# A change to a kernel

A Trainium2 kernel in Tile. Each change is traced through the code before it is run; then its result is given, and at the end why.

## The inputs

From the reference program:

~~~python
D_MODEL = 1024
BATCH = 1
SEQ = 4096
DEPTH = 1
DEC_BATCH = 1
DEC_SEQ = 32
PAST_LEN = 4096
CHUNK = 64
WINDOW = 128
D_MIX = D_MODEL
ATTN_WIDTH = D_MIX // 2
GLA_WIDTH = D_MIX - ATTN_WIDTH
HEAD_DIM = 64
N_HEADS = ATTN_WIDTH // HEAD_DIM
N_KV_HEADS = 2
GQA_GROUP = N_HEADS // N_KV_HEADS
ROT_DIM = HEAD_DIM // 4
ROPE_THETA = 500000.0
GLA_HEADS = 4
GLA_DV = GLA_WIDTH // GLA_HEADS
GLA_DK = GLA_DV // 2
GLA_RANK = 16
GATE_TAU = 16.0
NORM_EPS = 1e-6
IN_SIZES = (N_HEADS * HEAD_DIM, N_KV_HEADS * HEAD_DIM, N_KV_HEADS * HEAD_DIM, ATTN_WIDTH,
            GLA_HEADS * GLA_DK, GLA_HEADS * GLA_DK, GLA_WIDTH, GLA_WIDTH, GLA_RANK)
D_IN = sum(IN_SIZES)
kernel_name = 'hymba_swa_sink_gla_streaming_step'
_drawn_inputs = setup_inputs
def setup_inputs(seed: int = 0) -> dict:
    key = jax.random.key(seed)
    ks = jax.random.split(key, 13)
    nrm = jax.random.normal
    f32 = jnp.float32
    return {
        'x_prompt': nrm(ks[0], (BATCH, SEQ, D_MODEL), f32),
        'x_sample': nrm(ks[1], (DEC_BATCH, DEC_SEQ, D_MODEL), f32),
        'cache_k': nrm(ks[2], (DEPTH, DEC_BATCH, WINDOW, N_KV_HEADS, HEAD_DIM), f32),
        'cache_v': nrm(ks[3], (DEPTH, DEC_BATCH, WINDOW, N_KV_HEADS, HEAD_DIM), f32),
        'state_gla': 0.5 * nrm(ks[4], (DEPTH, DEC_BATCH, GLA_HEADS, GLA_DK, GLA_DV), f32),
        'norm_pre_w': 1.0 + 0.01 * nrm(ks[5], (DEPTH, D_MODEL), f32),
        'w_in': nrm(ks[6], (DEPTH, D_MODEL, D_IN), f32) * (D_MODEL ** -0.5),
        'attn_sinks': 0.5 * nrm(ks[7], (DEPTH, N_HEADS), f32),
        'w_gk_up': nrm(ks[8], (DEPTH, GLA_RANK, GLA_HEADS * GLA_DK), f32) * (GLA_RANK ** -0.5),
        'b_gk': 0.1 * nrm(ks[9], (DEPTH, GLA_HEADS * GLA_DK), f32),
        'gla_norm_w': 1.0 + 0.01 * nrm(ks[10], (DEPTH, GLA_DV), f32),
        'w_out': nrm(ks[11], (DEPTH, D_MIX, D_MODEL), f32) * (D_MIX ** -0.5),
        'norm_post_w': 1.0 + 0.01 * nrm(ks[12], (DEPTH, D_MODEL), f32),
    }
def setup_inputs(seed=0):
    import zlib
    import numpy as np
    out = dict(_drawn_inputs(seed))
    spreads = {}
    factors = {'norm_pre_w': 3.659,
     'attn_sinks': 64.0,
     'gla_norm_w': 38.265,
     'norm_post_w': 46.317,
     'cache_k': 8.0,
     'cache_v': 8.0,
     'state_gla': 3.75}
    for name, (base, spread) in spreads.items():
        noise = np.random.default_rng([zlib.crc32(name.encode()), seed]).standard_normal(out[name].shape)
        drawn = base * np.exp(spread * noise) if base else spread * noise
        out[name] = __import__('jax').numpy.asarray(drawn.astype(out[name].dtype))
    for name, factor in factors.items():
        out[name] = (out[name] * factor).astype(out[name].dtype)
    return out
~~~

## The kernel

This version passes the check below. Parts that the changes do not touch are left out, as marked.

~~~python
from contextlib import ExitStack
import concourse.bass as bass
import concourse.tile as tile
from concourse import mybir
from concourse.masks import make_identity
from concourse._compat import with_exitstack
F32 = mybir.dt.float32
BF16 = mybir.dt.bfloat16
U8 = mybir.dt.uint8
F32R = mybir.dt.float32r
I32 = mybir.dt.int32
AF = mybir.ActivationFunctionType
ALU = mybir.AluOpType
AX = mybir.AxisListType
PSUM = bass.MemoryType.PSUM
DRAM = bass.MemoryType.DRAM
P = 128
D = 1024
KC = D // P
SEQ = 4096
# ... lines 21 to 27 stand in the diff
@with_exitstack
def hybrid_kernel(
    ctx: ExitStack,
    tc: tile.TileContext,
    x: bass.AP,
    xT: bass.AP,
    w_in: bass.AP,
    w_out: bass.AP,
    npre: bass.AP,
    npost: bass.AP,
    gnw: bass.AP,
    bgk: bass.AP,
    wup: bass.AP,
    sinks: bass.AP,
    ckT: bass.AP,
    cv: bass.AP,
    state: bass.AP,
# ... lines 45 to 51 stand in the diff
    nsp: bass.AP,
    nks: bass.AP,
    nvs: bass.AP,
    nss: bass.AP,
):
    nc = tc.nc
    T = SEQ + NS
    NBLK = SEQ // TB
    LAST = NBLK - 1
    SB = NBLK // 2
    XB = TB + NS
    wp = ctx.enter_context(tc.tile_pool(name="wp", bufs=1))
    cp = ctx.enter_context(tc.tile_pool(name="cp", bufs=1))
    xp = ctx.enter_context(tc.tile_pool(name="xp", bufs=6))
    sp = ctx.enter_context(tc.tile_pool(name="sp", bufs=3))
    wk = ctx.enter_context(tc.tile_pool(name="wk", bufs=1))
    dp = ctx.enter_context(tc.tile_pool(name="dp", bufs=1, space=DRAM))
    pm = ctx.enter_context(tc.tile_pool(name="pm", bufs=4, space=PSUM))
    pc = ctx.enter_context(tc.tile_pool(name="pc", bufs=4, space=PSUM))
    mixg_d = dp.tile([512, T], F32, name="mixg_d")
    mixa_d = dp.tile([512, T], F32, name="mixa_d")
    rs_d = dp.tile([T, 1], F32, name="rs_d")
    BUFS = {"A": (2048, 6), "B": (2048, 6), "C": (2048, 6), "D": (2048, 6), "E": (4096, 3), "F": (1024, 10)}
    def tl(tag, shape, name, dt=F32):
        n = 2 if dt == BF16 else 4
        for d_ in shape[1:]:
            n *= d_
        assert n <= BUFS[tag][0], (name, n)
        return wk.tile(shape, dt, name=name, tag=tag, bufs=BUFS[tag][1])
    def mm_bank(name):
        return pm.tile([P, 512], F32, name=name, tag="mm")
    def ch_bank(name):
        return pc.tile([P, 512], F32, name=name, tag="ch")
    nc.scalar.preload_act_table_set("natural_log_exp_and_others")
    npre_sb = cp.tile([P, KC], F32, name="npre_sb")
    nc.sync.dma_start(npre_sb, npre)
    def rsqrt_mean(out, ssum, n, width, tag):
        rows, n_ = ssum.shape
        w_ = sp.tile([P, 4, width], F32, name=f"w_{tag}", tag=f"rw{width}", bufs=2)
        v, l, r0, q = [w_[:rows, j, :n_] for j in range(4)]
        nc.vector.tensor_scalar(v, ssum, 1.0 / n, EPS, op0=ALU.mult, op1=ALU.add)
        nc.scalar.activation(l, v, AF.Ln)
        nc.scalar.activation(r0, l, AF.Exp, scale=-0.5)
        nc.vector.tensor_tensor(q, r0, r0, op=ALU.mult)
        nc.vector.tensor_tensor(q, q, v, op=ALU.mult)
        nc.vector.tensor_scalar(q, q, -0.5, 1.5, op0=ALU.mult, op1=ALU.add)
        nc.vector.tensor_tensor(out, r0, q, op=ALU.mult)
    def split(hi, lo, src, eng=None):
        nc.scalar.activation(hi, src, AF.Copy)
        (eng or nc.vector).tensor_tensor(lo, src, hi.bitcast(F32), op=ALU.subtract)
    def split_w(hi, lo, st, scale):
        nc.scalar.activation(hi, st, AF.Copy, scale=scale)
        nc.vector.scalar_tensor_tensor(lo, st, scale, hi.bitcast(F32), op0=ALU.mult, op1=ALU.subtract)
    def stage():
        return xp.tile([P, 2 * XB], F32, name="xst", tag="xst", bufs=3)
    def wa_tiles(pre):
        return [[wp.tile([P, 512], F32R, name=f"{pre}a{k}{s}", tag=f"wa{k}{s}") for s in "hl"] for k in range(KC)]
    def wb_tiles(pre):
        return [[wp.tile([P, 768], F32R, name=f"{pre}b{k}{s}", tag=f"wb{k}{s}") for s in "hl"] for k in range(KC)]
    def load_x(blk, pre, srcs):
        nt = XB if (blk == SB and pre != "o") else TB
        t0 = blk * TB
        hs, ls = [], []
        for h in range(KC // 2):
            st = stage()[:, : 2 * nt].rearrange("p (c t) -> p c t", t=nt)
            src = srcs[h // 2][h % 2 * 2 * P : (h % 2 * 2 + 2) * P].rearrange("(c p) t -> p c t", p=P)
            nc.sync.dma_start(st[:, :, :TB], src[:, :, t0 : t0 + TB])
            if nt == XB:
                nc.sync.dma_start(st[:, :, TB:], src[:, :, SEQ:T])
            hi = xp.tile([P, 2, XB], F32R, name=f"{pre}xh", tag="xh")
            lo = xp.tile([P, 2, XB], F32R, name=f"{pre}xl", tag="xl")
            split(hi[:, :, :nt], lo[:, :, :nt], st, nc.gpsimd)
# ... lines 124 to 126 left out
    def stack_tile(pre):
        t_ = tl("E", [P, KC, P], f"{pre}stk", F32R)
        nc.gpsimd.memset(t_.bitcast(F32), 0.0)
        return t_
    def stack_sample(pre, hs, ls):
        t_ = stack_tile(pre)
        for k in range(KC):
            nc.gpsimd.tensor_copy(t_[:, k, 0:NS], hs[k][:, TB:XB].bitcast(F32))
            nc.gpsimd.tensor_copy(t_[:, k, NS : 2 * NS], ls[k][:, TB:XB].bitcast(F32))
        return t_
    def load_stack(pre, srcs):
        t_ = stack_tile(pre)
        for h in range(2):
            st = stage()[:, : 4 * NS].rearrange("p (c t) -> p c t", t=NS)
            nc.sync.dma_start(st, srcs[h][:, SEQ:T].rearrange("(c p) t -> p c t", p=P))
            ks = slice(4 * h, 4 * h + 4)
            split(t_[:, ks, 0:NS], t_[:, ks, NS : 2 * NS], st)
        return t_
    def proj_T(ps, w_of, hs, ls, n):
# ... lines 146 to 151 left out
    def proj_N(pss, w_of, passes_of):
        for k in range(KC):
            passes = passes_of(k)
            cols = 0
            for i, (a, hl) in enumerate(passes):
                for g, ps in enumerate(pss):
                    nc.tensor.matmul(ps, a, w_of(k, hl, g), start=(k == 0 and i == 0),
                                     stop=(k == KC - 1 and i == len(passes) - 1))
                    cols += ps.shape[1]
            yield cols / 2.4
    def tile_passes(hs, ls, t):
        ts_ = slice(t * P, t * P + P)
        return lambda k: ((hs[k][:, ts_], 0), (hs[k][:, ts_], 1), (ls[k][:, ts_], 0))
    def stack_passes(stk):
        return lambda k: ((stk[:, k], 0), (stk[:, k], 1))
    def unstack(outs):
        zs = []
        for o_ in outs:
            wd = o_.shape[1]
# ... lines 171 to 178 left out
    G = {}
    def gla_consts():
        ident = cp.tile([P, P], F32, name="ident")
# ... lines 182 to 204 left out
        for t_ in gts + bd + sbd:
            nc.gpsimd.memset(t_.bitcast(F32), 0.0)
        for t_ in ats:
# ... lines 208 to 212 left out
        G.update(ident=ident, gnw=gnw_sb, bgk=bgk_sb, msk=msk, rst=rst, wu=wu, gts=gts, ats=ats, bd=bd, sbd=sbd, p=Sp, s=Ss, nb=0, nt=0)
# ... lines 214 to 219 left out
        G.update(wa=wa)
    def gla_weights_b():
        wb = wb_tiles("g")
        wc = [wp.tile([P, KC, 272], F32R, name=f"gc{s}", tag=f"wc{s}") for s in "hl"]
# ... lines 224 to 233 left out
        G.update(wb=wb, wc=wc)
    def load_gla(blk):
# ... lines 236 to 238 left out
        for key, t0, n in [("p", blk * TB, TB)] + ([("s", SEQ, NS)] if blk == SB else []):
            ntl, pt = max(1, n // P), min(n, P)
# ... lines 241 to 249 left out
            R = xp.tile([P, min(n, TB)], F32, name="R" + key, tag="R" + key, bufs=1)
# ... lines 251 to 255 left out
    def gla_proj(blk, loaded):
        hs, ls, rss = loaded
        last = blk == SB
        wa, wb, wc = G["wa"], G["wb"], G["wc"]
        keys = [("p", blk * TB, TB)] + ([("s", SEQ, NS)] if last else [])
        cs = []
        for (key, t0, n), (rs, R) in zip(keys, rss):
# ... lines 263 to 273 left out
        for j, nm in ((0, "q"), (1, "k")):
            sc = 0.125 if j == 0 else 1.0
            ps = None
            for c2 in range(2):
                cc = (2 * j + c2) * P
                w_of = lambda k: (wa[k][0][:, cc : cc + P], wa[k][1][:, cc : cc + P])
                if last:
                    ps = mm_bank("psb")
# ... lines 282 to 285 left out
                        nc.vector.scalar_tensor_tensor(qk_tile(c, nm)[:, c2, :n], ps[:, off : off + n], sc, c["R"][:, :n], op0=ALU.mult, op1=ALU.mult)
                        off += n
                else:
                    ps = mm_bank("psb") if ps is None else ps
# ... lines 290 to 298 left out
    def gla_proj_s(blk, loaded):
# ... lines 300 to 302 left out
    def gla_proj_n(c, passes_of):
        wb, wc = G["wb"], G["wc"]
        if True:
            pt = min(c["n"], P)
            c["gl"] = []
            for i in range(max(1, c["n"] // P)):
                pss = [mm_bank("psn") for _ in range(3)]
# ... lines 310 to 333 left out
    def gla_chain(c):
        key, t0, n, qf, kf = c["key"], c["t0"], c["n"], c["q"], c["k"]
        ident, bgk_sb = G["ident"], G["bgk"]
        ntl, pt = max(1, n // P), min(n, P)
# ... lines 338 to 355 left out
        nc.scalar.activation(ta, ta, AF.Exp, scale=-1.0)
        nc.scalar.activation(ta, ta, AF.Ln, bias=1.0)
# ... lines 358 to 370 left out
        nc.scalar.activation(tb, ta, AF.Exp, scale=1.0 / 16)
        nc.scalar.activation(ta, ta, AF.Exp, scale=-1.0 / 16)
        nc.scalar.activation(fm, cm, AF.Exp, scale=1.0 / 16)
# ... lines 374 to 385 left out
        def scores(i):
            tw = slice(i * P, i * P + P)
            at = G["ats"][G["nt"] % 2]
            G["nt"] += 1
            for d_, s_ in zip(bd, (qh, ql)):
                for e_ in range(2):
                    r_ = slice(64 * e_, 64 * e_ + 64)
# ... lines 393 to 401 left out
            kn = tl("F", [P, 256], "kn")
# ... lines 403 to 406 left out
        def outputs(i, at, kn):
            tw = slice(i * P, i * P + P)
            vf, sg = c["v"][i], c["g"][i]
            Sm = tl("F", [P, 2, P], "Sm")
            nc.vector.tensor_tensor(Sm, G[key], fm[:, :, i].unsqueeze(2).to_broadcast([P, 2, P]), op=ALU.mult)
            for e_ in range(2):
                r_ = slice(64 * e_, 64 * e_ + 64)
                split(sbd[0][r_, :, e_, :], sbd[1][r_, :, e_, :], Sm[r_])
            pu = ch_bank("pu")[:, :256].rearrange("p (a e) -> p a e", a=2)
            for h in range(4):
                p_, b_ = h // 2, 64 * (h % 2)
                nc.tensor.matmul(pu[b_ : b_ + 64, p_, :], kn[:, h * 64 : (h + 1) * 64], vf[:, h * P : (h + 1) * P], start=True, stop=True)
            Sn = tl("F", [P, 2, P], "Sn")
            nc.vector.tensor_tensor(Sn, pu, Sm, op=ALU.add)
            nc.vector.tensor_tensor(Sn, Sn, el[:, :, i].unsqueeze(2).to_broadcast([P, 2, P]), op=ALU.mult)
            G[key] = Sn
            po = ch_bank("po")
            for p_ in range(2):
                for e_ in range(2):
                    h = 2 * p_ + e_
                    nc.tensor.matmul(po[:, h * P : (h + 1) * P], at[:, h, :], vf[:, h * P : (h + 1) * P], start=(e_ == 0), stop=False)
                for n_, (a_, b_) in enumerate(((qh, sbd[0]), (qh, sbd[1]), (ql, sbd[0]))):
                    nc.tensor.matmul(po[:, 256 * p_ : 256 * p_ + 256], a_[:, p_, tw], b_[:, p_], start=False, stop=(n_ == 2))
            og = tl("A", [P, 512], "og")[:pt]
            nc.scalar.activation(og, po[:pt], AF.Square)
            s4 = sp.tile([P, 4], F32, name="s4", tag="s4", bufs=2)[:pt]
            nc.vector.tensor_reduce(s4, og.rearrange("p (h e) -> p h e", h=4), axis=AX.X, op=ALU.add)
            rh = sp.tile([P, 4], F32, name="rh", tag="rh", bufs=2)[:pt]
            rsqrt_mean(rh, s4, P, 4, "h")
            for h in range(4):
                hs_ = slice(h * P, (h + 1) * P)
                nc.vector.scalar_tensor_tensor(og[:, hs_], po[:pt, hs_], rh[:, h : h + 1], sg[:, hs_], op0=ALU.mult, op1=ALU.mult)
            return og
        mx = tl("E", [P, 4, TB], "mxg")
        def mixT(i, og):
            px = ch_bank("px").rearrange("p (h t) -> p h t", t=P)
            for h in range(4):
                nc.tensor.transpose(px[:, h, :pt], og[:, h * P : (h + 1) * P], ident[:pt, :pt])
            nc.scalar.copy(mx[:, :, i * P : i * P + pt], px[:, :, :pt])
        yield 13000
        a0 = scores(0)
        yield 2500
        if ntl == 2:
            a1 = scores(1)
            yield 1300
        o0 = outputs(0, *a0)
        yield 2600
        if ntl == 2:
            o1 = outputs(1, *a1)
        yield 2600
        mixT(0, o0)
        yield 2600
        if ntl == 2:
            mixT(1, o1)
        nc.sync.dma_start(mixg_d[:, t0 : t0 + n].rearrange("(c p) t -> p c t", p=P), mx[:, :, :n])
        if key == "s":
            nc.sync.dma_start(nss, G["s"])
        elif c["blk"] == LAST:
            nc.sync.dma_start(nsp, G["p"])
    A = {}
    shuf = [(i + 8) % 16 if i < 16 else i for i in range(32)]
    def attn_weights_a():
        wa = wa_tiles("a")
        for k in range(KC):
            st = stage()[:, :512]
            nc.sync.dma_start(st, w_in[k * P : (k + 1) * P, 768:1280])
            split_w(wa[k][0], wa[k][1], st, npre_sb[:, k : k + 1])
        A.update(wa=wa)
    def attn_weights_b():
        wb = wb_tiles("a")
        for k in range(KC):
            for a_, b_ in ((512, 768), (0, 512)):
# ... lines 479 to 493 stand in the diff
            h0 = kb[64 * g : 64 * g + 64, g, 0, off : off + n]
            oth = 64 - 64 * g
            nc.scalar.activation(h0, src, AF.Copy)
# ... lines 497 to 507 stand in the diff
        hs, ls = loaded
        last = blk == SB
        t0 = blk * TB
        wa, wb = A["wa"], A["wb"]
        cs = [dict(key="p", t0=t0, n=TB, off=0, blk=blk, q=[])]
        if last:
            cs.append(dict(key="s", t0=SEQ, n=NS, off=TB, blk=blk, q=[]))
        for c in cs:
            n = c["n"]
            smp = c["key"] == "s"
            small = lambda nm, w_: sp.tile([P, w_], F32, name=nm, tag="s" + nm, bufs=1) if smp else tl("F", [P, TB], nm)
            c["R"], c["RC"], c["RS"] = [small(nm, NS)[:, :n] for nm in ("Ra", "RC", "RS")]
            row_scale(c["t0"], n, c["R"])
            nc.sync.dma_start(c["RC"], cosT[:, c["t0"] : c["t0"] + n])
            nc.sync.dma_start(c["RS"], sinT[:, c["t0"] : c["t0"] + n])
            nc.gpsimd.tensor_tensor(c["RC"], c["RC"], c["R"], op=ALU.mult)
            nc.gpsimd.tensor_tensor(c["RS"], c["RS"], c["R"], op=ALU.mult)
            c["sg"] = small("sg", 4 * NS).rearrange("p (c t) -> p c t", t=NS) if smp else tl("E", [P, 4, TB], "sgT")
        def rot(src, c):
            m, n = src.shape[1], c["n"]
            if n < P:
                raw, sw = [sp.tile([P, 1, NS], F32, name=nm + "s", tag=nm + "s", bufs=2) for nm in ("raw", "sw")]
            else:
                raw, sw = [tl("C", [P, 2, TB], nm)[:, :m, :n] for nm in ("raw", "sw")]
            nc.scalar.copy(raw, src)
            nc.vector.stream_shuffle(sw, raw, shuf)
            nc.gpsimd.tensor_tensor(sw, sw, c["RS"].unsqueeze(1).to_broadcast([P, m, n]), op=ALU.mult)
            nc.vector.tensor_tensor(raw, raw, c["RC"].unsqueeze(1).to_broadcast([P, m, n]), op=ALU.mult)
            nc.vector.tensor_tensor(raw, raw, sw, op=ALU.add)
            return raw
        def use_k(src, c):
            n = c["n"]
            kr = rot(src, c)[:, 0]
            c["kr"] = kr
            kb = wp.tile([P, 2, 2, P + TB], F32R, name="kb", tag="wch" if blk % 2 == (0 if c["key"] == "p" else 1) else "wcl")
            if c["key"] == "s":
# ... lines 544 to 575 stand in the diff
                m, n = src.shape[1], c["n"]
                jj = j
                xa = c["sg"][:, jj : jj + m, :n]
                nc.vector.tensor_tensor(xa, src, c["R"].unsqueeze(1).to_broadcast([P, m, n]), op=ALU.mult)
                e = sp.tile([P, 1, NS], F32, name="eas", tag="raws", bufs=2) if n < P else tl("C", [P, 2, TB], "ea")[:, :m, :n]
                nc.scalar.activation(e, xa, AF.Exp, scale=-1.0)
                nc.scalar.activation(e, e, AF.Ln, bias=1.0)
                nc.scalar.activation(e, e, AF.Exp, scale=-1.0)
                nc.gpsimd.tensor_tensor(xa, xa, e, op=ALU.mult)
            return use
        kvs = [(wb, 512, use_k), (wb, 640, use_v)]
        qs = [(wb, j * P, use_q) for j in range(4)]
        gs = [(wa, j * P, use_g(j)) for j in range(4)]
        pairs = [gs[:2], gs[2:], kvs, qs[:2], qs[2:]] if blk == 0 else [kvs, gs[:2], gs[2:], qs[:2], qs[2:]]
        for pair in pairs:
            if last:
                for w, cc, use in pair:
                    ps = mm_bank("psa")
                    yield from proj_T(ps[:, :XB], lambda k: (w[k][0][:, cc : cc + P], w[k][1][:, cc : cc + P]), hs, ls, XB)
                    for c in cs:
                        use(ps[:, c["off"] : c["off"] + c["n"]].unsqueeze(1), c)
            else:
                ps = mm_bank("psa").rearrange("p (c t) -> p c t", t=TB)
                for j, (w, cc, use) in enumerate(pair):
                    yield from proj_T(ps[:, j], lambda k: (w[k][0][:, cc : cc + P], w[k][1][:, cc : cc + P]), hs, ls, TB)
                if pair is kvs:
                    use_k(ps[:, 0:1], cs[0])
                    use_v(ps[:, 1:2], cs[0])
                else:
                    pair[0][2](ps, cs[0])
# ... lines 606 to 703 stand in the diff
        def store():
            nc.sync.dma_start(mixa_d[:, t0 : t0 + n].rearrange("(c p) t -> p c t", p=P), sgT[:, :, :n])
        units = [(i, g) for i in range(ntl) for g in range(2)]
        return [(scores, transp, values, i, g, store if (i, g) == units[-1] else None, vtransp if g == 0 else None) for i, g in units]
    pipe = []
    def attn_chain(c):
        U = 26400 / 22.5
        first = True
        for unit in (attn_units(c) if c is not None else [None, None]):
            if first and c is not None:
                yield 2 * U
            if unit is not None and unit[6] is not None:
                unit[6](unit[3])
            if unit is not None:
                pipe.append([unit, unit[0](unit[3], unit[4])])
            yield (1 if first and c is not None else 2) * U
            first = False
            if len(pipe) > (2 if unit is not None else 0) and len(pipe[0]) == 3:
                (_, _, val, i, g, store, _), _, pts = pipe.pop(0)
                val(i, g, pts)
                if store is not None:
                    store()
            yield U
            if len(pipe) > (1 if unit is not None else 0) and len(pipe[0 if unit is None else -2]) == 2:
                q = pipe[0 if unit is None else -2]
                q.append(q[0][1](q[0][3], q[0][4], q[1]))
            yield 2 * U
    O = {}
    def out_weights(half):
        if half == 0:
            ones_c = cp.tile([P, 1], F32, name="ones_c")
            nc.vector.memset(ones_c, 1.0)
            O.update(ones=ones_c, w=[None, None])
        O["w"][half] = (wa_tiles, wb_tiles)[half]("o")
        if True:
            for k in range(KC):
                st = stage()[:, :512]
                nc.sync.dma_start(st, w_out[k * P : (k + 1) * P, 512 * half : 512 * half + 512])
                d_ = O["w"][half][k]
                split_w(d_[0][:, :512], d_[1][:, :512], st, G["gnw"] if k >= 4 else O["ones"])
        if half == 1:
            npw = wp.tile([P, D], F32, name="npw", tag="wch")
            nc.sync.dma_start(npw, npost.to_broadcast([P, D]))
            O.update(npw=npw)
    def load_out(blk):
        if blk == NBLK:
            return load_stack("o", (mixa_d, mixg_d))
        return load_x(blk, "o", (mixa_d, mixg_d))
    def out_proj(blk, loaded):
        w, npw = O["w"], O["npw"]
# ... lines 754 to 768 stand in the diff
            if smp:
                pss = unstack(pss)
            s2 = sp.tile([P, 2], F32, name="s2", tag="s2", bufs=2)[:pt]
            yt = [tl("A", [P, 512], "yt")[:pt] for g in range(2)]
            for g in range(2):
                nc.scalar.activation(yt[g], pss[g][:pt], AF.Square, accum_out=s2[:, g : g + 1])
            sm = sp.tile([P, 1], F32, name="sm", tag="sm", bufs=2)[:pt]
            nc.vector.tensor_tensor(sm, s2[:, 0:1], s2[:, 1:2], op=ALU.add)
            rp = sp.tile([P, 1], F32, name="rp", tag="rp", bufs=2)[:pt]
            rsqrt_mean(rp, sm, D, 1, "p")
            for g in range(2):
                gs = slice(512 * g, 512 * g + 512)
                nc.vector.scalar_tensor_tensor(yt[g], pss[g][:pt], rp, npw[:pt, gs], op0=ALU.mult, op1=ALU.mult)
                nc.gpsimd.tensor_tensor(yt[g], yt[g], xn[:, gs], op=ALU.add)
                nc.sync.dma_start(y[r0 : r0 + pt, gs], yt[g])
        return []
    phases = []
    for b in range(NBLK):
        phases.append((load_gla, gla_proj, gla_chain, b))
        if b == SB:
            phases.append((None, gla_proj_s, gla_chain, None))
    for b in range(NBLK):
        phases.append((load_attn, attn_proj, attn_chain, b))
    for b in range(NBLK // 2):
        phases.append((load_out, out_proj, None, b))
    phases.append((load_out, out_proj, None, NBLK))
    for b in range(NBLK // 2, NBLK):
        phases.append((load_out, out_proj, None, b))
    def chains(before, fn, cs, flush):
        yield from before or ()
        for c in cs:
            yield from fn(c)
        if flush:
            yield from fn(None)
    with tc.manual_schedule(engines={mybir.EngineType.PE}):
        nxt = load_gla(0)
        gla_weights_a()
        gla_consts()
        gla_weights_b()
        chain = None
        for s_, (ld, pj, ch, b) in enumerate(phases):
            cur = nxt
            if (pj, b) == (gla_proj, LAST):
                attn_weights_a()
                attn_consts()
            if (pj, b) == (attn_proj, 0):
                attn_weights_b()
            if (pj, b) == (attn_proj, LAST):
                out_weights(0)
            if (pj, b) == (out_proj, 0):
                out_weights(1)
            if pj is not gla_proj_s:
                later = [p for p in phases[s_ + 1 :] if p[0] is not None]
                nxt = later[0][0](later[0][3]) if later else None
            box = []
            def filler():
                box.append((yield from pj(b, cur)))
            fl = filler()
            credit = 0.0
            while chain is not None and not box:
                want = next(chain, None)
                if want is None:
                    chain = None
                    break
                credit -= want
                while credit < 0 and not box:
                    credit += next(fl, 0.0)
            for _ in fl:
                pass
            if ch is not None:
                if chain is not None and pj is not gla_proj_s:
                    for _ in chain:
                        pass
                    chain = None
                chain = chains(chain, ch, box[0], (pj, b) == (attn_proj, LAST))
        for _ in chain or ():
            pass
def _consts(np):
    T = SEQ + NS
    e = (-np.arange(8, dtype=np.float32) * np.float32(2.0 / 16)).astype(np.float64)
    inv = (500000.0 ** e).astype(np.float32)
    ang = (np.arange(T).astype(np.float32)[:, None] * inv[None, :]).astype(np.float64)
    cos, sin = np.cos(ang).astype(np.float32), np.sin(ang).astype(np.float32)
    cosT = np.ones((P, T), np.float32)
    sinT = np.zeros((P, T), np.float32)
    for h in range(2):
        b = 64 * h
        cosT[b : b + 8] = cos.T
        cosT[b + 8 : b + 16] = cos.T
        sinT[b : b + 8] = -sin.T
# ... lines 859 to 877 stand in the diff
        "w_in": g["w_in"][0],
        "w_out": g["w_out"][0],
        "npre": g["norm_pre_w"][0].reshape(KC, P).T,
        "npost": g["norm_post_w"],
# ... lines 882 to 895 stand in the diff
        "y": (SEQ + NS, D),
        "nkp": (P, P),
        "nvp": (P, P),
        "nsp": (P, 2, P),
        "nks": (NS, P),
        "nvs": (NS, P),
        "nss": (P, 2, P),
    }
    nc = _bacc.Bacc("TRN2", target_bir_lowering=False, num_devices=1)
    args = [nc.dram_tensor(k, a.shape, mybir.dt.from_np(a.dtype), kind="ExternalInput").ap() for k, a in arrs.items()]
    args += [nc.dram_tensor("out_" + k, s, F32, kind="ExternalOutput").ap() for k, s in outs.items()]
    with tile.TileContext(nc) as tc:
        hybrid_kernel(tc, *args)
    r = _run(nc, [arrs], core_ids=[0]).results[0]
    o = {k: np.asarray(r["out_" + k]) for k in outs}
    st = lambda a: a.transpose(1, 0, 2).reshape(1, 1, 4, 64, P)
    return (
        o["y"][None, :SEQ],
        o["y"][None, SEQ:],
        o["nkp"].reshape(1, 1, P, 2, 64),
        o["nvp"].reshape(1, 1, P, 2, 64),
        st(o["nsp"]),
        o["nks"].reshape(1, 1, NS, 2, 64),
        o["nvs"].reshape(1, 1, NS, 2, 64),
        st(o["nss"]),
    )
~~~

## The check

Each version is built for the chip and then run in the instruction-level simulator with its race detector on. The run must end, and the outputs must be finite and agree with the reference within bounds. A version can fail by a data race, a semaphore race, a deadlock, NaN or inf, wrong values, a read of memory that it has not written, or a refusal by the build. The simulator fills memory that was never written with NaN and refuses most reads of bytes that still belong to an earlier tile. Tile gives a tile its slot at its first write; tiles of one tag take their slots in the order in which the code first writes them, while other ready work may be reordered; a deadlock over slots is found when the kernel is built.

## Change 1, to the kernel above

~~~diff
--- before.py
+++ after.py
@@ -21,7 +21,6 @@
 NS = 32
 TB = 256
 EPS = 1e-6
-NEG = -1e30
 NA = 1280
 NG = 1552
 NN = 1040
@@ -45,7 +44,6 @@
     cosT: bass.AP,
     sinT: bass.AP,
     causal: bass.AP,
-    wmask: bass.AP,
     y: bass.AP,
     nkp: bass.AP,
     nvp: bass.AP,
@@ -479,15 +477,12 @@
                 st = stage()[:, : b_ - a_]
                 nc.sync.dma_start(st, w_in[k * P : (k + 1) * P, a_:b_])
                 split_w(wb[k][0][:, a_:b_], wb[k][1][:, a_:b_], st, npre_sb[:, k : k + 1])
-        A.update(wb=wb, kb=None, v=None)
+        A.update(wb=wb, kb=None, v=(None, None))
     def attn_consts():
-        sk = cp.tile([P, 8], F32, name="sk")
-        nc.sync.dma_start(sk, sinks.to_broadcast([P, 8]))
-        sk8 = cp.tile([P, 8], F32, name="sk8")
-        nc.vector.tensor_scalar(sk8, sk, 8.0, None, op0=ALU.mult)
-        wm = cp.tile([P, 256], F32, name="wm")
-        nc.sync.dma_start(wm, wmask[0])
-        A.update(sk=sk, sk8=sk8, wm=wm)
+        sk = cp.tile([P, 4], F32, name="sk")
+        for e_ in range(2):
+            nc.sync.dma_start(sk[64 * e_ : 64 * e_ + 64], sinks[:, e_ * 4 : e_ * 4 + 4].to_broadcast([64, 4]))
+        A.update(sk=sk)
     def kv_split(kf, kb, off, n):
         for g in range(2):
             src = kf[64 * g : 64 * g + 64, :n]
@@ -497,11 +492,6 @@
             nc.scalar.activation(kb[oth : oth + 64, g, 0, off : off + n], src, AF.Copy)
             nc.vector.tensor_tensor(kb[64 * g : 64 * g + 64, g, 1, off : off + n], src, h0.bitcast(F32), op=ALU.subtract)
             nc.vector.tensor_tensor(kb[oth : oth + 64, g, 1, off : off + n], src, h0.bitcast(F32), op=ALU.subtract)
-    def v_split(vn, rows):
-        v2 = tl("F", [P, 2, 2, 64], "v2", F32R)
-        vv = vn.rearrange("p (g d) -> p g d", g=2)
-        split(v2[:rows, :, 0, :], v2[:rows, :, 1, :], vv)
-        return v2
     def load_attn(blk):
         return load_x(blk, "a", (xT[0:512], xT[512:1024]))
     def attn_proj(blk, loaded):
@@ -544,32 +534,35 @@
                 kc = tl("F", [P, P], "kc")
                 nc.sync.dma_start(kc, ckT)
                 kv_split(kc, kb, 0, P)
-            elif blk == 0:
-                nc.gpsimd.memset(kb[:, :, :, 0:P].bitcast(F32), 0.0)
-            else:
+            elif blk > 0:
                 nc.gpsimd.tensor_copy(kb[:, :, :, 0:P], A["kb"][:, :, :, TB : TB + P].bitcast(F32))
             if c["key"] == "p":
                 A["kb"] = kb
             kv_split(kr, kb, P, n)
             c["kb"] = kb
         def use_v(src, c):
-            c["vT"] = (sp.tile([P, NS], F32, name="vTs", tag="vTs", bufs=1) if c["key"] == "s" else tl("F", [P, TB], "vT"))[:, : c["n"]]
-            nc.vector.tensor_tensor(c["vT"], src[:, 0], c["R"], op=ALU.mult)
+            n = c["n"]
+            c["vT"] = sp.tile([P, 64], F32, name="vTs", tag="vTs", bufs=1) if n < P else tl("F", [P, TB], "vT")
+            if n < P:
+                nc.gpsimd.memset(c["vT"], 0.0)
+            nc.vector.tensor_tensor(c["vT"][:, :n], src[:, 0], c["R"], op=ALU.mult)
         def use_q(src, c):
             n = c["n"]
             qr = rot(src, c)
             for b in range(qr.shape[1]):
                 if n < P:
                     if not c["q"]:
-                        c["qall"] = tl("E", [P, 4, 2, P], "q2s", F32R)
+                        c["qall"] = tl("D", [P, 4, 1, 2, 64], "q2s", F32R)
                         nc.gpsimd.memset(c["qall"].bitcast(F32), 0.0)
                     q2 = c["qall"][:, len(c["q"])]
                 else:
-                    q2 = tl("D", [P, 2, TB], "q2", F32R)
+                    q2 = tl("D", [P, 4, 2, 64], "q2", F32R)
+                tw = min(n, 64)
                 for e_ in range(2):
                     r_, o_ = slice(64 * e_, 64 * e_ + 64), slice(64 - 64 * e_, 128 - 64 * e_)
-                    nc.scalar.activation(q2[r_, e_, :n], qr[r_, b], AF.Copy)
-                    nc.vector.tensor_tensor(q2[o_, e_, :n], qr[r_, b], q2[r_, e_, :n].bitcast(F32), op=ALU.subtract)
+                    qv = qr[r_, b].rearrange("p (s t) -> p s t", t=tw)
+                    nc.scalar.activation(q2[r_, :, e_, :tw], qv, AF.Copy)
+                    nc.vector.tensor_tensor(q2[o_, :, e_, :tw], qv, q2[r_, :, e_, :tw].bitcast(F32), op=ALU.subtract)
                 c["q"].append(q2)
         def use_g(j):
             def use(src, c):
@@ -606,98 +599,131 @@
         return cs
     def attn_units(c):
         key, t0, n, blk, kb, sgT = c["key"], c["t0"], c["n"], c["blk"], c["kb"], c["sg"]
-        ident, sk, sk8 = G["ident"], A["sk"], A["sk8"]
-        ntl, pt = max(1, n // P), min(n, P)
-        if key == "s":
+        ident, sk = G["ident"], A["sk"]
+        smp = key == "s"
+        ntl, nu, pt = max(1, n // P), min(2, (n + 63) // 64), min(n, P)
+        if smp:
             cvt = tl("F", [P, P], "cvt")
             nc.sync.dma_start(cvt, cv)
-            vs = [v_split(cvt, P)]
-        elif blk == 0:
-            v2 = tl("F", [P, 2, 2, 64], "v2", F32R)
-            nc.gpsimd.memset(v2.bitcast(F32), 0.0)
-            vs = [v2]
-            wm1 = tl("F", [P, 256], "wm1")
-            nc.sync.dma_start(wm1, wmask[1])
+            vp = tl("F", [P, 2, 2, 64], "v2", F32R)
+            vv = cvt.rearrange("p (g d) -> p g d", g=2)
+            split(vp[:, :, 0, :], vp[:, :, 1, :], vv)
+            vs = [(vp, None)]
         else:
             vs = [A["v"]]
         def vtransp(i):
-            pv = ch_bank("pvt")
-            nc.tensor.transpose(pv[:pt, :P], c["vT"][:, i * P : i * P + pt], ident)
-            fin = key == "s" or (blk == LAST and i == ntl - 1)
+            pv = ch_bank("pvt").rearrange("p (s c) -> p s c", c=P)
+            v2, vd = tl("F", [P, 2, 2, 64], "v2", F32R), tl("B", [P, 2, 2, 2, 64], "vd", F32R)
+            if not smp:
+                nc.tensor.transpose(pv[:, 0], c["vT"][:, i * P : i * P + P], ident)
+            for s_ in range(nu):
+                o_ = i * P + 64 * s_
+                for r_ in (0, 64):
+                    nc.tensor.transpose(pv[r_ : r_ + 64, 1 + s_], c["vT"][:, o_ : o_ + 64], ident)
+            fin = smp or (blk == LAST and i == ntl - 1)
             if fin:
-                nc.tensor.transpose(pv[:pt, P : 2 * P], c["kr"][:, i * P : i * P + pt], ident)
-            vn = tl("F", [P, 2 * P], "vn")[:pt]
-            wd = 2 * P if fin else P
-            nc.scalar.copy(vn[:, :wd], pv[:pt, :wd])
-            if fin:
-                nc.sync.dma_start(nvp if key == "p" else nvs, vn[:, :P])
-                nc.sync.dma_start(nkp if key == "p" else nks, vn[:, P:])
-            vs.append(v_split(vn[:, :P], pt))
-            if key == "p":
+                nc.tensor.transpose(pv[:pt, 3], c["kr"][:, i * P : i * P + pt], ident)
+                vn = tl("F", [P, 2 * P], "vn")[:pt]
+                nc.scalar.copy(vn[:, :P], pv[:pt, 1 if smp else 0])
+                nc.scalar.copy(vn[:, P:], pv[:pt, 3])
+                nc.sync.dma_start(nvs if smp else nvp, vn[:, :P])
+                nc.sync.dma_start(nks if smp else nkp, vn[:, P:])
+            pvg = pv.rearrange("p s (g d) -> p s g d", g=2)
+            if not smp:
+                split(v2[:, :, 0, :], v2[:, :, 1, :], pvg[:, 0])
+            split(vd[:, :nu, :, 0, :], vd[:, :nu, :, 1, :], pvg[:, 1 : 1 + nu])
+            vs.append((v2, vd))
+            if not smp:
                 A["v"] = vs[-1]
-        nk = P + pt
+        def parts(i, u):
+            o_ = i * P
+            if not smp and blk == 0 and i == 0:
+                return (o_ + P, 64, None, 0) if u == 0 else (o_ + P, P, 0, None)
+            if u == 0:
+                return (o_, P + min(pt, 64), 0, P)
+            return (o_ + 64, P + 64, 64, 0)
         def scores(i, g):
-            wm = wm1 if (blk == 0 and i == 0) else A["wm"]
-            mx = sp.tile([P, 4], F32, name="mx", tag="mx")[:pt]
-            ll = sp.tile([P, 4], F32, name="ll", tag="ll")[:pt]
+            mx = sp.tile([P, 2, 2], F32, name="mx", tag="mx")
+            ll = sp.tile([P, 2, 2], F32, name="ll", tag="ll")
             pps = []
-            for b in range(2):
-                ps = ch_bank("pss").rearrange("p (c k) -> p c k", c=2)
-                pp = tl("A", [P, 2, 256], "pp")
-                for e_ in range(2):
-                    a_ = c["q"][2 * g + b][:, e_, i * P : i * P + P]
-                    nc.tensor.matmul(ps[:, e_, :nk], a_, kb[:, g, 0, i * P : i * P + nk], start=True, stop=False)
-                    nc.tensor.matmul(ps[:, e_, :nk], a_, kb[:, g, 1, i * P : i * P + nk], start=False, stop=True)
-                for e_ in range(2):
-                    hl = 2 * b + e_
-                    nc.vector.tensor_tensor_reduce(pp[:pt, e_, :nk], ps[:pt, e_, :nk], wm[:pt, :nk], 1.0, sk8[:pt, 4 * g + hl : 4 * g + hl + 1],
-                                                   op0=ALU.add, op1=ALU.max, accum_out=mx[:, hl : hl + 1])
+            pss = []
+            for u in range(nu):
+                ps = ch_bank("pss")[:, :384].rearrange("p (b k) -> p b k", b=2)
+                k0, nk, _, _ = parts(i, u)
+                for b in range(2):
+                    a_ = c["q"][2 * g + b][:, 2 * i + u].rearrange("p e t -> p (e t)")
+                    for hl in range(2):
+                        nc.tensor.matmul(ps[:, b, :nk], a_, kb[:, g, hl, k0 : k0 + nk], start=(hl == 0), stop=(hl == 1))
+                nc.vector.tensor_reduce(mx[:, u], ps[:, :, :nk], axis=AX.X, op=ALU.max)
+                pss.append(ps)
+            skb = sk[:, 2 * g : 2 * g + 2].unsqueeze(1).to_broadcast([P, nu, 2])
+            nb = sp.tile([P, 2, 2], F32, name="nb", tag="nb")
+            nc.vector.scalar_tensor_tensor(nb[:, :nu], mx[:, :nu], 0.125, skb, op0=ALU.mult, op1=ALU.max)
+            es = sp.tile([P, 2, 2], F32, name="es", tag="es")
+            nc.vector.tensor_tensor(es[:, :nu], skb, nb[:, :nu], op=ALU.subtract)
+            nc.vector.tensor_scalar(nb[:, :nu], nb[:, :nu], -1.0, None, op0=ALU.mult)
+            nc.scalar.activation(es[:, :nu], es[:, :nu], AF.Exp)
+            for u in range(nu):
+                nk = parts(i, u)[1]
+                pp = tl("A", [P, 2, 192], "pp")
+                if nk % 64:
+                    nc.gpsimd.memset(pp, 0.0)
+                for b in range(2):
+                    nc.scalar.activation(pp[:, b, :nk], pss[u][:, b, :nk], AF.Exp, scale=0.125, bias=nb[:, u, b : b + 1], accum_out=ll[:, u, b : b + 1])
                 pps.append(pp)
-            gs = slice(4 * g, 4 * g + 4)
-            nb = sp.tile([P, 4], F32, name="nb", tag="nb")[:pt]
-            nc.vector.tensor_scalar(nb, mx, -0.125, None, op0=ALU.mult)
-            es = sp.tile([P, 4], F32, name="es", tag="es")[:pt]
-            nc.vector.tensor_tensor(es, nb, sk[:pt, gs], op=ALU.add)
-            for hl in range(4):
-                pv_ = pps[hl // 2][:pt, hl % 2, :nk]
-                nc.scalar.activation(pv_, pv_, AF.Exp, scale=0.125, bias=nb[:, hl : hl + 1], accum_out=ll[:, hl : hl + 1])
-            nc.scalar.activation(es, es, AF.Exp)
-            nc.vector.tensor_tensor(ll, ll, es, op=ALU.add)
-            nc.vector.reciprocal(ll, ll)
-            for hl in range(4):
-                pv_ = pps[hl // 2][:pt, hl % 2, :nk]
-                nc.vector.tensor_scalar(pv_, pv_, ll[:, hl : hl + 1], None, op0=ALU.mult)
+            nc.vector.tensor_tensor(ll[:, :nu], ll[:, :nu], es[:, :nu], op=ALU.add)
+            nc.vector.reciprocal(ll[:, :nu], ll[:, :nu])
+            for u in range(nu):
+                nk = parts(i, u)[1]
+                for b in range(2):
+                    nc.vector.tensor_scalar(pps[u][:, b, :nk], pps[u][:, b, :nk], ll[:, u, b : b + 1], None, op0=ALU.mult)
             return pps
         def transp(i, g, pps):
-            out = []
-            for kbk in range(2):
-                kn = P if kbk == 0 else pt
-                px = ch_bank("ppT").rearrange("p (h t) -> p h t", t=P)
-                for hl in range(4):
-                    nc.tensor.transpose(px[:kn, hl, :pt], pps[hl // 2][:pt, hl % 2, kbk * P : kbk * P + kn], ident[:pt, :pt])
-                ph = tl("B", [P, 4, P], "ph", F32R)[:kn, :, :pt]
-                pl = tl("B", [P, 4, P], "pl", F32R)[:kn, :, :pt]
-                split(ph, pl, px[:kn, :, :pt])
-                out.append((ph, pl, kn))
-            return out
+            pf = mm_bank("ppF").rearrange("p (u t) -> p u t", u=2)
+            px = mm_bank("ppC").rearrange("p (u t) -> p u t", u=2)
+            fu, cu = [], []
+            for u in range(nu):
+                _, _, fo, co = parts(i, u)
+                for b in range(2):
+                    if fo is not None:
+                        nc.tensor.transpose(pf[:, u, b * P : b * P + P], pps[u][:, b, fo : fo + P], ident)
+                    if co is not None:
+                        nc.tensor.transpose(px[:64, u, b * P : b * P + P], pps[u][:, b, co : co + 64], ident)
+                if fo is not None:
+                    fu.append(u)
+                if co is not None:
+                    cu.append(u)
+            ph = tl("B", [P, 2, 256], "ph", F32R)
+            pl = tl("B", [P, 2, 256], "pl", F32R)
+            pd = tl("B", [P, 2, 256], "pd", F32R)
+            f_, c_ = slice(fu[0], fu[-1] + 1), slice(cu[0], cu[-1] + 1)
+            split(ph[:, f_], pl[:, f_], pf[:, f_])
+            nc.scalar.activation(pd[:64, c_], px[:64, c_], AF.Copy)
+            nc.vector.tensor_tensor(pd[64:, c_], px[:64, c_], pd[:64, c_].bitcast(F32), op=ALU.subtract)
+            return ph, pl, pd
         oTs = {}
         def values(i, g, pts):
             if i not in oTs:
                 oTs[i] = tl("C", [P, 4, P], "oT")
             oT = oTs[i]
-            po = ch_bank("poT").rearrange("p (h t) -> p h t", t=P)
-            m = 0
-            for kbk, (ph, pl, kn) in enumerate(pts):
-                va = vs[i + kbk][:kn, g].rearrange("p a d -> p (a d)")
-                for mv in (ph, pl):
-                    nc.tensor.matmul(po[:, :, :pt], va, mv, start=(m == 0), stop=(m == 3))
-                    m += 1
-            ol = tl("C", [64, 4, P], "ol")[:, :, :pt]
-            nc.scalar.copy(ol, po[64:128, :, :pt])
+            ph, pl, pd = pts
+            po = mm_bank("poT").rearrange("p (u t) -> p u t", u=2)
+            for u in range(nu):
+                _, _, fo, co = parts(i, u)
+                ms = []
+                if fo is not None:
+                    va = vs[i + u][0][:, g].rearrange("p a d -> p (a d)")
+                    ms += [(va, ph), (va, pl)]
+                if co is not None:
+                    ms.append((vs[i + 1 - u][1][:, u, g].rearrange("p a d -> p (a d)"), pd))
+                for m, (va, mv) in enumerate(ms):
+                    nc.tensor.matmul(po[:, u], va, mv[:, u], start=(m == 0), stop=(m == len(ms) - 1))
+            ol = tl("C", [64, 2, 256], "ol")[:, :nu]
+            nc.scalar.copy(ol, po[64:128, :nu])
+            pov, olv = [t_.rearrange("p u (b e t) -> p u b e t", b=2, e=2) for t_ in (po[0:64, :nu], ol)]
             for e_ in range(2):
-                nc.vector.tensor_tensor(oT[64 * e_ : 64 * e_ + 64, 2 * g : 2 * g + 2, :pt],
-                                        po[0:64].rearrange("p (b e) t -> p b e t", e=2)[:, :, e_, :pt],
-                                        ol.rearrange("p (b e) t -> p b e t", e=2)[:, :, e_], op=ALU.add)
+                ov = oT[64 * e_ : 64 * e_ + 64, 2 * g : 2 * g + 2, : 64 * nu].rearrange("p b (u t) -> p u b t", u=nu)
+                nc.vector.tensor_tensor(ov, pov[:, :, :, e_], olv[:, :, :, e_], op=ALU.add)
             if g == 1:
                 ts_ = slice(i * P, i * P + pt)
                 nc.gpsimd.tensor_tensor(sgT[:, :, ts_], sgT[:, :, ts_], oT[:, :, :pt], op=ALU.mult)
@@ -754,15 +780,15 @@
         early = {}
         if blk == 0:
             for i in range(2):
-                early[i] = [mm_bank("pso") for _ in range(2)]
-                yield from proj_N(early[i][:1], lambda k, hl, g_: w[0][k][hl][:, :512], tile_passes(loaded[0], loaded[1], i))
+                early[i] = [mm_bank("pso")]
+                yield from proj_N(early[i], lambda k, hl, g_: w[0][k][hl][:, :512], tile_passes(loaded[0], loaded[1], i))
         smp = blk == NBLK
         pt = NS if smp else P
         for i in range(1 if smp else 2):
             r0 = blk * TB + i * P
             xn = tl("E", [P, D], "xo")[:pt]
             nc.sync.dma_start(xn, x[r0 : r0 + pt])
-            pss = early[i] if early else [mm_bank("pso") for _ in range(2)]
+            pss = early[i] + [mm_bank("pso")] if early else [mm_bank("pso") for _ in range(2)]
             passes = stack_passes(loaded) if smp else tile_passes(loaded[0], loaded[1], i)
             for g in (1,) if early else (0, 1):
                 yield from proj_N([pss[g]], lambda k, hl, g_: w[g][k][hl][:, :512], passes)
@@ -859,19 +885,14 @@
         sinT[b + 8 : b + 16] = sin.T
     j, i = np.arange(P)[:, None], np.arange(P)[None, :]
     causal = (j <= i).astype(np.int32)
-    wmask = np.zeros((3, P, 256), np.float32)
-    wmask[0, :64, 192:] = NEG
-    wmask[0, 64:, :64] = NEG
-    wmask[1] = wmask[0]
-    wmask[1, :, :128] = NEG
-    return cosT, sinT, causal, wmask
+    return cosT, sinT, causal
 def kernel(**inputs):
     import numpy as np
     import concourse.bacc as _bacc
     from concourse.bass_utils import run_bass_kernel_spmd as _run
     g = {k: np.asarray(v) for k, v in inputs.items()}
     x = np.concatenate([g["x_prompt"][0], g["x_sample"][0]], axis=0)
-    cosT, sinT, causal, wmask = _consts(np)
+    cosT, sinT, causal = _consts(np)
     arrs = {
         "x": x,
         "xT": x.T,
@@ -882,14 +903,13 @@
         "gnw": g["gla_norm_w"][0].reshape(P, 1),
         "bgk": g["b_gk"][0].reshape(2, P).T,
         "wup": g["w_gk_up"][0],
-        "sinks": g["attn_sinks"],
+        "sinks": g["attn_sinks"][0].reshape(4, 2).T.reshape(1, 8),
         "ckT": g["cache_k"][0, 0].reshape(P, P).T,
         "cv": g["cache_v"][0, 0].reshape(P, P),
         "state": g["state_gla"][0, 0].reshape(2, P, P).transpose(1, 0, 2),
         "cosT": cosT,
         "sinT": sinT,
         "causal": causal,
-        "wmask": wmask,
     }
     arrs = {"in_" + k: np.ascontiguousarray(v) for k, v in arrs.items()}
     outs = {
~~~

### Trace

1. The diff, hunk by hunk.
 - `NEG` and `wmask` go, with DRAM input, tile `wm` and argument.
 - `A["v"]` starts as `(None, None)`; `sk` becomes [128,4], two DMAs of 64 partitions.
 - `v_split` goes. `use_k` no longer zeroes `kb[..., 0:P]` in block 0.
 - `vT` of the sample becomes [P,64], zeroed first. `qall` moves from tag E to D; `q2` becomes [P,4,2,64].
 - `attn_units`: queries in units of 64, with `parts` giving key ranges; `vtransp` builds `v2` and `vd`; `scores` keeps two `pss` on tag `ch`; `transp` and `values` take `ppF`, `ppC`, `poT` from `mm_bank` (tag `mm`, 4 bufs) instead of `ch_bank`.
 - `out_proj` holds one early bank per `i` instead of two.
 - Host: sinks reordered, mask removed.

2. Arguments and sinks. `cosT, sinT, causal` then `y`: order agrees on both sides. Host sinks `reshape(4,2).T.reshape(1,8)` give columns e*4+j = sink[2j+e]. Partition half e holds column 2g+b, that is head 4g+2b+e. `q2` puts e=0 in columns 0..63 and e=1 in 64..127 after `(e t)`, so score rows 64e.. are head e. This agrees.

3. Windows. The removed mask let rows 0..63 see keys 0..191 and rows 64..127 see 64..255. `parts` gives u=0 `(o_, 192, 0, P)` and u=1 `(o_+64, 192, 64, 0)`: the same sets. In block 0, i=0, u=0 reads 64 keys from column P and u=1 reads 128; the never-written `kb[..., 0:P]` is outside. At i=1 the range starts at 128, already written. Block 1 copies `TB:TB+P`, written by block 0's `kv_split(kr, kb, P, 256)`. No unwritten read here.

4. Values. For u=1, fo=64 covers current tile keys 0..127 and pairs with `vs[i+1][0]`; co=0 covers the previous tile's second half and pairs with `vs[i][1][:,1]`. For u=0, fo=0 pairs with `vs[i][0]`, co=128 with `vs[i+1][1][:,0]`. In block 0, i=0, only `vs[1]` is touched. `pd` has hi in rows 0..63, lo in 64..127, and `vd` repeats the 64 tokens on both halves, so K=128 sums both. Arithmetic holds.

5. Sample. nk=128+32=160; 160%64=32, so `pp` is zeroed and columns 160..191 transpose as zeros. `vT` columns 32..63 are zero. Padding rows of `qall` are zero, so their scores are finite. Only `[:pt]` of the result is used.

6. Sizes and operands. `pp` 1536 ≤ 2048; `vd`, `ph`, `pl`, `pd` 2048 each on B; `qall` 2048 on D. `pss` uses 384 columns of a 512 bank; `ppF` and `ppC` fill one bank each. The subtraction for `pd[64:]` has one PSUM input and one SBUF input; the Trainium skill's PSUM page allows one PSUM tensor input per VectorE instruction. GpSimd touches only SBUF. Closed.

7. B slots. At a `vtransp` the live set is one `ph, pl, pd` (unit n-2), two older `vd` and the new one: 6 of 6. `values(n-2)` comes before `transp(n-1)`, which then reuses three. It fits.

8. D slots. Block SB takes p0, qall, p1..p3. The next block writes its q pairs after 20480 and 25600 filler units; `scores(1,0)` is issued at 11U and `scores(1,1)` at 16U, U=26400/22.5=1173.3, that is 12907 and 18773. The releases are issued before. Closed.

9. Tag `mm` during attention projection. One `psa` is accumulating, and an older one and `poT` may be draining, beside `ppF` and `ppC`. The older one and `poT` drain without later PE work, so nothing cycles.

10. Tag `mm` in `out_proj(0)`. Does the attention chain still run there? The chain of LAST is created after `attn_proj(LAST)`; any older chain is drained first by `for _ in chain: pass`. It therefore starts fresh in the `out_proj, 0` phase. Its yields are 2U, then scores of unit 0, U, U, 2U, scores of unit 1, 2U, U, then `transp` of unit 0. That `transp` is reached at 2+1+1+2+2+1 = 9U = 10560.

11. The filler at that point. `proj_N` with one bank yields 3·512/2.4 = 640 per k. `early[0]` and `early[1]` take 16 steps, 10240. Credit is then 10240−10560 = −320, so one more `next(fl)` runs. It enters i=0, forms `early[i] + [mm_bank("pso")]`, issues k=0 of that third bank and yields; total 10880. Then `transp` is traced.

12. Banks at that moment. `early[0]` is read by Square and again by the final multiply, which needs `rp`, which needs `s2[:, 1:2]` from the third bank. `early[1]` is read only at i=1. The third bank has k=1..7 still to come. Three of four are held by work needing PE instructions traced later. `ppF` takes the fourth on its first transpose.

13. Can `ppC` obtain one? Unit (0,0) of LAST has both parts, so the order is `pf[:,0]`, `px[:64,0]`, `pf`, `px`, and so on. The first `px` transpose is the second PE instruction. `ppF` cannot be released first: its remaining transposes stand behind that `px` transpose, and `split(ph, pl, pf)` after them. PE is under `tc.manual_schedule(engines={...PE})`, so its order is the code's. The third bank's k=1 also stands behind it.

14. Could the reduction of `early` to one bank each be the cure? It leaves two banks until the third `pso` is begun; the 4U `transp` (4693) fits with at most `early[0]` in progress. From 10240 to 15360 only one bank is left, and 9U falls inside. Five banks are required of four.

15. Forecast. Windows, values and padding close. The fault is the slot cycle on tag `mm`: `ppC` waits for a bank, and every holder waits on PE instructions behind `ppC`. It follows from fixed yields, not from timing, and should appear when the kernel is built, before any number is computed.

Verdict before the run: it deadlocks (chance of passing: 6 in 100).

### Result

The version deadlocked.

~~~text
DeadlockException: Deadlock detected!
Tile oxh_18381 (needed by I-18383, InstActivation from kernel.py::98) is waiting for a slot of tag 'xh' of pool 'xp' (bufs=6); all of that tag's slots are held by oxh_17707, oxh_17713, oxh_17719, oxh_17725, oxh_18369, oxh_18375.
Tile xst_18791 (needed by I-18792, InstDMACopy from kernel.py::116) is waiting for a slot of tag 'xst' (without tag= or offset=, a tile's tag is its name) of pool 'xp' (bufs=3); all of that tag's slots are held by xst_18379, xst_18385, xst_18785.
Tile ppC_18566 (needed by I-18568, InstMatmult from kernel.py::691) is waiting for a slot of tag 'mm' of pool 'pm' (bufs=4); all of that tag's slots are held by ppF_18565, pso_18391, pso_18489, pso_18561.
Tile xo_18821 (needed by I-18822, InstDMACopy from kernel.py::790) is waiting for a slot of tag 'E' of pool 'wk' (bufs=3); all of that tag's slots are held by sgT_17737, xo_18559, xo_18687.
If the tiles on a line above must be live at the same time, raise bufs= for their tag or give some of them another tag.
  line 927, in kernel: with tile.TileContext(nc) as tc:
~~~

## Why change 1 failed

Another version passed the same check. Against the failing version (the hunks that bear on the fault; 3 others are left out):

~~~diff
--- before.py
+++ after.py
@@ -707,7 +709,7 @@
                 oTs[i] = tl("C", [P, 4, P], "oT")
             oT = oTs[i]
             ph, pl, pd = pts
-            po = mm_bank("poT").rearrange("p (u t) -> p u t", u=2)
+            po = ch_bank("poT").rearrange("p (u t) -> p u t", u=2)
             for u in range(nu):
                 _, _, fo, co = parts(i, u)
                 ms = []
@@ -775,20 +777,22 @@
         if blk == NBLK:
             return load_stack("o", (mixa_d, mixg_d))
         return load_x(blk, "o", (mixa_d, mixg_d))
+    def out_early(blk, loaded):
+        O["early"] = [mm_bank("pso") for i in range(2)], loaded
+        for i in range(2):
+            yield from proj_N(O["early"][0][i : i + 1], lambda k, hl, g_: O["w"][0][k][hl][:, :512], tile_passes(loaded[0], loaded[1], i))
     def out_proj(blk, loaded):
         w, npw = O["w"], O["npw"]
-        early = {}
+        early = None
         if blk == 0:
-            for i in range(2):
-                early[i] = [mm_bank("pso")]
-                yield from proj_N(early[i], lambda k, hl, g_: w[0][k][hl][:, :512], tile_passes(loaded[0], loaded[1], i))
+            early, loaded = O["early"]
         smp = blk == NBLK
         pt = NS if smp else P
         for i in range(1 if smp else 2):
             r0 = blk * TB + i * P
             xn = tl("E", [P, D], "xo")[:pt]
             nc.sync.dma_start(xn, x[r0 : r0 + pt])
-            pss = early[i] + [mm_bank("pso")] if early else [mm_bank("pso") for _ in range(2)]
+            pss = [early[i], mm_bank("pso")] if early else [mm_bank("pso") for _ in range(2)]
             passes = stack_passes(loaded) if smp else tile_passes(loaded[0], loaded[1], i)
             for g in (1,) if early else (0, 1):
                 yield from proj_N([pss[g]], lambda k, hl, g_: w[g][k][hl][:, :512], passes)
@@ -815,7 +819,9 @@
             phases.append((None, gla_proj_s, gla_chain, None))
     for b in range(NBLK):
         phases.append((load_attn, attn_proj, attn_chain, b))
-    for b in range(NBLK // 2):
+    phases.append((load_out, out_early, None, 0))
+    phases.append((None, out_proj, None, 0))
+    for b in range(1, NBLK // 2):
         phases.append((load_out, out_proj, None, b))
     phases.append((load_out, out_proj, None, NBLK))
     for b in range(NBLK // 2, NBLK):
@@ -841,9 +847,9 @@
                 attn_weights_b()
             if (pj, b) == (attn_proj, LAST):
                 out_weights(0)
-            if (pj, b) == (out_proj, 0):
+            if pj is out_early:
                 out_weights(1)
-            if pj is not gla_proj_s:
+            if ld is not None:
                 later = [p for p in phases[s_ + 1 :] if p[0] is not None]
                 nxt = later[0][0](later[0][3]) if later else None
             box = []
@@ -861,11 +867,11 @@
                     credit += next(fl, 0.0)
             for _ in fl:
                 pass
+            if chain is not None and (ch is not None and ld is not None or pj is out_early):
+                for _ in chain:
+                    pass
+                chain = None
             if ch is not None:
-                if chain is not None and pj is not gla_proj_s:
-                    for _ in chain:
-                        pass
-                    chain = None
                 chain = chains(chain, ch, box[0], (pj, b) == (attn_proj, LAST))
         for _ in chain or ():
             pass
~~~

The rule comes from the message and the code: tag `mm` has four slots, and PE issues in code order under `tc.manual_schedule`. The change put `ppF` and `ppC`, which replace `ppT`, and `poT` on `mm_bank` instead of `ch_bank`, while `out_proj(0)` still runs as filler beside the last attention chain.

The two early banks take 16 steps of 640, or 10240. `transp` of the first unit falls due at 9U = 10560, so a 17th step opens the third bank, `[mm_bank("pso")]`, and issues its first three matmuls. Then `ppF_18565` takes the fourth slot, and the second transpose, I-18568, needs `ppC_18566`. The listed holders are exactly ppF and three pso tiles. Releasing ppF needs transposes behind I-18568; releasing each pso needs later pso matmuls also behind it: the rest of the third bank's for pso_18391 and pso_18561, and those of the second bank of `i = 1` for pso_18489. The `xh`, `xst` and `xo` lines are likely downstream waits.

The repair makes the two early banks a phase, `out_early`, and drains the chain (`pj is out_early`) before `out_proj` opens a third bank, so early banks plus ppF and ppC make four. `poT` returns to `ch_bank`. This is a cure. In the kernel before the change the chain used only `ch` banks, so `pso` could hold all four `mm` slots.

On a chip. The build stops while the instructions are being ordered, so no program exists and nothing reaches a chip.

The trace in hindsight. The forecast was right. Steps 11 to 13 decided it: 16 × 640 = 10240, 9U = 10560, 17 steps = 10880, then the first `px` transpose as the second PE instruction. The ids agree: pso_18561, ppF_18565 and I-18568 leave room for three matmuls and one transpose between.

Step 8's figures 20480 and 25600 rest on the body of `proj_T`, which is left out. The result names the `mm` holders of step 12 and lists no wait on tags B or D; it does not test the values of steps 2 to 5.

To carry over. When tiles move to another PSUM tag in code interleaved with a filler on an engine kept in code order, step the yields of both and count the slots of that tag held at each new tile's first write. Count as held any bank whose release needs an instruction issued later on that engine.
